# A change to a kernel

A Trainium2 kernel in Tile. Each change is traced through the code before it is run; then its result is given, and at the end why.

## The inputs

From the reference program:

~~~python
D_MODEL = 1024
BATCH = 1
SEQ = 512
DEPTH = 1
GRID_W = 64
CTX_LEN = 256
EPS = 1e-6
MLA_HEADS = 4
MLA_Q_LORA = 256
MLA_KV_LORA = 128
MLA_NOPE = 128
MLA_ROPE = 64
MLA_V = 128
MLA_WIDTH = MLA_HEADS * MLA_V
ROPE_BASE = 10000.0
ATTN_BLOCK = 128
HG_HEADS = 4
HG_K = 128
HG_V = 64
HG_WIDTH = HG_HEADS * HG_V
HG_CHUNK = 64
FN_GROUPS = 4
FN_GROUP_DIM = 64
FN_WIDTH = FN_GROUPS * FN_GROUP_DIM
MIX_WIDTH = MLA_WIDTH + HG_WIDTH + FN_WIDTH
FFN_HIDDEN = -(-8 * D_MODEL // (3 * 256)) * 256
O_CQ = 0
O_CKV = O_CQ + MLA_Q_LORA
O_KR = O_CKV + MLA_KV_LORA
O_HQ = O_KR + MLA_ROPE
O_HFF = O_HQ + HG_HEADS * HG_K
O_HFB = O_HFF + HG_HEADS * HG_K
O_HI = O_HFB + HG_HEADS * HG_K
O_HG = O_HI + HG_WIDTH
O_FN = O_HG + HG_WIDTH
IN_WIDTH = O_FN + FN_WIDTH
DEPTH_2 = 2
D_FF = 4 * D_MODEL
NORM_EPS = 1e-6
N_EVEN = (DEPTH_2 + 1) // 2
N_ODD = DEPTH_2 // 2
GDN_HEADS = 8
GDN_HEAD_DIM = 64
GDN_WIDTH = GDN_HEADS * GDN_HEAD_DIM
GDN_CONV = 4
GDN_CHUNK = 64
SC_CONV = 3
NSA_HEADS = 16
def setup_inputs(seed=0):
    out = dict(first_inputs(seed))
    for name, value in second_inputs(seed + 1).items():
        if name != "x":
            out[name + "_2"] = value
    return out
def setup_inputs(seed=0):
    import zlib
    import numpy as np
    out = dict(_drawn_inputs(seed))
    spreads = {}
    factors = {'norm1_g': 4.46,
     'q_norm_g': 8.0,
     'kv_norm_g': 8.0,
     'hg_norm_g': 7.572,
     'mix_norm_2': 38.477,
     'mlp_norm_2': 200.0,
     'final_norm_2': 190.141,
     'ev_o_norm_2': 200.0,
     'od_cmp_pos_2': 200.0,
     'norm2_g': 8.0,
     'od_cmp_k_w1_2': 23.272,
     'od_cmp_k_w2_2': 23.176,
     'od_w_in_2': 8.0,
     'od_cmp_v_w1_2': 8.0,
     'od_cmp_v_w2_2': 8.0,
     'od_w_out_2': 8.0}
    for name, (base, spread) in spreads.items():
        noise = np.random.default_rng([zlib.crc32(name.encode()), seed]).standard_normal(out[name].shape)
        drawn = base * np.exp(spread * noise) if base else spread * noise
        out[name] = jnp.asarray(drawn.astype(out[name].dtype))
    for name, factor in factors.items():
        out[name] = (out[name] * factor).astype(out[name].dtype)
    return out
~~~

## The kernel

This version passes the check below. Parts that the changes do not touch are left out, as marked.

~~~python
import math
from contextlib import ExitStack
from itertools import islice
import concourse.bass as bass
import concourse.tile as tile
from concourse import mybir
F32 = mybir.dt.float32
F32R = mybir.dt.float32r
U32 = mybir.dt.uint32
I32 = mybir.dt.int32
AF = mybir.ActivationFunctionType
OP = mybir.AluOpType
# ... lines 13 to 45 left out
class Body:
# ... lines 47 to 53 left out
    def tags(self, **k):
        for n, bufs in k.items():
            self.pools[n] = self.pool(n, bufs)
# ... lines 57 to 59 left out
    def t(self, tag, shape, dtype=F32, name=None):
        return self.pools[tag].tile(list(shape), dtype, name=name or tag, tag=tag)
# ... lines 62 to 91 left out
    def wplan(self, items, n=1):
        self.todo = iter(items)
        self.ahead = [self.wraw(*next(self.todo)) for _ in range(n)]
# ... lines 95 to 111 left out
    def fm(self, *a, **k):
        for _ in self.fmg(*a, **k):
# ... lines 114 to 131 left out
                n += 1
                for e in list(self.lights):
                    if due(e):
                        light(e)
                while need and need not in self.done:
                    force()
            while self.lights:
                force()
    def tm(self, *a, **k):
        for _ in self.tmg(*a, **k):
            pass
    def tmg(self, out, W, h, rows, cols=slice(None), k0=0, last=True):
        wh, wl = W
        kt = wh.shape[1]
        for k in range(kt):
            self.mm3(out, h[0](k0 + k)[:, rows], h[1](k0 + k)[:, rows], wh[:, k, cols], wl[:, k, cols],
                     k0 + k == 0, last and k == kt - 1)
            if k % 2:
                yield
    def parts(self, hi, lo, n):
        return [lambda k: hi[k // n][:, k % n], lambda k: lo[k // n][:, k % n]]
    def rsq(self, ss, n, v, r, a):
        nc = self.nc
        nc.vector.tensor_scalar(v, ss, 1.0 / n, 1e-6, op0=OP.mult, op1=OP.add)
        nc.vector.tensor_scalar(r.bitcast(I32), v.bitcast(I32), -0.5, float(0x5f3759df), op0=OP.mult, op1=OP.add)
        for _ in range(3):
            nc.vector.tensor_tensor(a, r, r, OP.mult)
            nc.vector.scalar_tensor_tensor(a, v, -0.5, a, op0=OP.mult, op1=OP.mult)
            nc.vector.scalar_tensor_tensor(r, a, 1.5, r, op0=OP.add, op1=OP.mult)
        return r
    def rsq_sm(self, ss, n, w):
        t = self.prs.tile([128, 3, 8], F32, name="rs", tag="rs")
        return self.rsq(ss, n, *[t[:, i, :w] for i in range(3)])
    def by_token(self, out, sq, n=1, sel=None):
        w = sq(0).shape[1] // 128
        sel = self.ones[:, 0:1] if sel is None else sel
        c = sel.shape[1]
        for t in range(w):
            for k in range(n):
                self.nc.tensor.matmul(out[:, c * t:c * t + c], sq(k)[:, t * 128:t * 128 + 128], sel, start=k == 0, stop=k == n - 1)
        return out[:, :c * w]
    def spread(self, out, r, D, lhs=None):
        w = r.shape[1]
        lhs = self.ones if lhs is None else lhs
        self.nc.vector.tensor_tensor(D.rearrange("p (t i) -> p t i", t=w), self.ident[:, None, :].to_broadcast([128, w, 128]),
                                     r[:, :, None].to_broadcast([128, w, 128]), OP.mult)
        for o in range(0, 128 * w, 512):
            e = min(o + 512, 128 * w)
            self.nc.tensor.matmul(out[:, o:e], lhs, D[:, o:e], start=True, stop=True)
    def vcol(self, n, i=None):
        v, (o, w) = (self.vec, VEC[n]) if n in VEC else (self.vec2, VEC2[n])
        return v[:, o:o + w] if i is None else v[:, o + i:o + i + 1]
    def phase(self):
        st = ExitStack()
        self.es = st
        return st
    def run(self):
        with ExitStack() as es:
            self.es = es
            self.pools = {}
            self.pc = self.pool("cst", 1)
            self.praw = self.pool("raw", 3)
            self.phi = self.pool("whi", 2)
            self.plo = self.pool("wlo", 2)
            self.psm_ = self.pool("sm", 12)
            self.prs = self.pool("rs", 2)
            self.tags(s=12, w=5)
            for ph in (self.block1, self.ffn1, self.gdn, self.mlp0, self.nsa, self.mlp1):
                if ph == self.ffn1:
                    self.pn = self.pool("pn", 1)
                    self.vec2 = self.pn.tile([128, NV2], F32, name="vec2")
                    self.nc.sync.dma_start(self.vec2, self.I["vec2"])
                with self.phase():
                    self.pools.pop("pt", None)
                    ph()
                self.es = es
                if self.stop == ph.__name__:
                    return
    def block1(self):
        self.tags(hp0=3, hp1=3, o=4)
# ... lines 212 to 218 stand in the diff
            self.tags(s2=2)
            self.psum(b=2, bb=3)
            self.mla()
        self.es = outer
    def mod_piece(self, pm, g, k, half):
        nc = self.nc
        raw = self.praw.tile([128, 1024], F32, name="raw", tag="raw")
        c = g * 2048 + half * 1024
        nc.sync.dma_start(raw, self.I["w_mod"][k * 128:(k + 1) * 128, c:c + 1024])
        yield 6
        for j in range(2):
            q = 32 * (2 * half + j)
            nc.tensor.matmul(pm[q:q + 32, :], self.cs[:, k, :], raw[:, j * 512:(j + 1) * 512], start=k == 0, stop=k == 7)
        yield 1
    def mods(self):
        pm = self.bank2(name="pm")
        pm = [pm[:, :512], pm[:, 512:]]
        for g in (1, 2):
            for k in range(8):
                for half in range(2):
                    yield from self.mod_piece(pm[g - 1], g, k, half)
        self.mod1, self.mod2 = [self.mod_turn(pm[i], 1 + i) for i in range(2)]
    def mod_turn(self, pm, g):
        nc = self.nc
        sm = self.t("w", [128, 512], name="mods")
        nc.vector.tensor_copy(sm, pm)
        pt = self.bank((128, 4, 128), name="pmt")
        for a in range(4):
            nc.tensor.transpose(pt[:, a, :], sm[:, a * 128:(a + 1) * 128], self.ident)
        m = self.pc.tile([128, 4, 4, 2], F32, name=f"mod{g}")
        b = self.vcol("b_mod")[:, g * 16:(g + 1) * 16].rearrange("p (j a) -> p j a", j=4)
        for i in range(2):
            nc.vector.tensor_tensor(m[:, :, :, i], pt.rearrange("p a (j i) -> p j a i", j=4)[:, :, :, i], b, OP.add)
        return m.rearrange("p j a i -> p (j a) i")
    def start(self):
        nc, I = self.nc, self.I
        self.vec = self.pc.tile([128, NV], F32, name="vec")
        nc.sync.dma_start(self.vec, I["vec"])
        xt, ct = [self.t("s", [128, 4, 512]) for _ in range(2)], self.t("s", [128, 8, 256])
        for k in range(4):
            nc.sync.dma_start(xt[k // 2][:, 2 * (k % 2):2 * (k % 2) + 2], I["xT"][:, 2 * k:2 * k + 2])
        self.cs = self.p1.tile([128, 8, 32], F32, name="cs")
        nc.gpsimd.memset(self.cs, 0.0)
        nc.scalar.activation(self.cs[:, :, 0:2], self.vcol("cc").rearrange("p (k i) -> p k i", i=2), AF.Silu)
        cst = self.pc.tile([128, NCST], F32, name="cst")
        nc.sync.dma_start(cst, I["cst"])
        c = lambda n: cst[:, CST[n][0]:CST[n][0] + CST[n][1]]
        self.ident = c("ident")
        self.bones = c("bones")
        self.hgm = self.p1.tile([128, 2, 6, 32], F32, name="hgm")
        nc.sync.dma_start(self.hgm, I["hgm"])
        self.ones = self.pc.tile([128, 128], F32, name="ones")
        nc.gpsimd.memset(self.ones, 1.0)
        def mod_load(h):
            raw = [self.t("s", [128, 2, 2, 512], name="wmod") for _ in range(4)]
            for k in range(8):
                w = I["w_mod"][k * 128:(k + 1) * 128, :2048].rearrange("p (j c) -> p j c", j=2)
                nc.sync.dma_start(raw[k // 2][:, k % 2], w[:, :, 512 * h:512 * h + 512])
            return raw
        def mod_half(pm, raw, wait):
            for kk in range(4):
                for q in range(4):
                    nc.tensor.matmul(pm[32 * q:32 * q + 32], self.cs[:, 2 * kk + q // 2, :], raw[kk][:, q // 2, q % 2],
                                     start=kk == 0, stop=kk == 3)
                yield wait
        raw = [mod_load(0)]
        self.wplan(self.block1_weights(), 2)
        raw.append(mod_load(1))
        for k in range(2):
            nc.sync.dma_start(ct[:, 4 * k:4 * k + 4], I["cT"][:, 4 * k:4 * k + 4])
        def norm(src, n, eng, wait):
            sqs = self.t("s", [128, 4, 512], name="sq")
            acc = sqs[:, 2, :n]
            for k in range(8):
                sq = sqs[:, k % 2, :n] if k else acc
                nc.scalar.activation(sq, src(k), AF.Square)
                if k:
                    eng.tensor_tensor(acc, acc, sq, OP.add)
            yield wait
            bb = self.bank2(name="ss")
# ... lines 299 to 315 left out
        hx = [[self.t("s", [128, 4, 512], F32R, "hx") for _ in range(2)] for _ in range(2)]
# ... lines 317 to 343 left out
        def conditions():
# ... lines 345 to 347 left out
                if h == 0 and "xn" not in self.done:
                    yield "xn"
                modulate(0, range(4 * h, 4 * h + 4), lambda k: xt[k // 4][:, k % 4], self.hx)
                self.done.add(f"h{h}")
            hc = [self.t("s", [128, 8, 256], F32R, "hc") for _ in range(2)]
            self.hc = [lambda k, i=i: hc[i][:, k] for i in range(2)]
            yield from norm(lambda k: ct[:, k], 256, nc.vector, 20)
            modulate(1, range(8), lambda k: ct[:, k], self.hc)
            self.done.add("hc")
        return [tokens(), conditions()]
    def block1_weights(self):
        w_in, w_tm = [lambda a, b, n=n, s=s: [(n, i, *s) for i in range(a, b)] for n, s in (("w_in", (8, 128)), ("w_tm", (4, 256)))]
        return ([("w_q", i, 4, 256) for i in range(4)] + w_in(0, 4) + w_tm(0, 2) + w_in(4, 8) + w_in(12, 14) + w_in(8, 12) + w_tm(2, 4)
                + [("dft", i, 2, 512) for i in range(4)] + [("dftc", 0, 2, 128), ("w_fourier", 0, 2, 256)])
    def gate(self, d, m, z, F, zc, FC):
        nc = self.nc
        i = d * 4 + m
        for src, dst in ((z, F[:, :, m, :]), (zc, FC[:, :, m, :])):
            nc.scalar.activation(dst, src.rearrange("p (c t) -> p c t", t=128), AF.Sigmoid)
            nc.vector.tensor_scalar(dst, dst, self.lb[:, 1, i:i + 1], self.lb[:, 0, i:i + 1], op0=OP.mult, op1=OP.add)
    def block1_in(self, rest):
        nc = self.nc
        Vl = [self.t("V", [128, 3, 256]) for _ in range(2)]
        self.V = lambda c: Vl[c // 3][:, c % 3]
        self.oacc = [self.t("o", [128, 512]) for _ in range(2)]
        def gates(d):
            F, FC = self.t("s", [128, 4, 4, 128], name="F"), self.t("fc", [128, 2, 4, 128])
            for ms in ((0,), (1,), (2,), (3,)) if d else ((0, 1), (2,), (3,)):
                W, z = {}, {}
                for m in ms:
                    W[m], z[m] = self.wnext(), self.bank(name="z")
                    yield from self.fmg(z[m], W[m], 0, 128, self.hx)
                if ms[0] + d == 0:
                    yield "hc"
                for m in ms:
                    zc = self.bank(name="zc", tag="b" if d else f"hb{m % 2}")[:, :256]
                    yield from self.fmg(zc, W[m], 0, 128, self.hc)
                    self.gate(d, m, z[m], F, zc, FC)
            self.spawn(self.hg_direction(d, F, FC))
        def project(evac):
            z = self.bank(name="z")
            yield from self.fmg(z, self.wnext(), 0, 128, self.hx)
            evac(z)
        def token_major(ts, evac):
            W = [self.wnext() for i in range(2)]
            for t0 in range(0, len(ts), 2):
                z = [self.bank(name="zt")[:, :256] for _ in range(2)]
                for i in range(2):
                    for j, t in enumerate(ts[t0:t0 + 2]):
                        yield from self.tmg(z[j], W[i], self.hx if t < 4 else self.hc, slice((t % 4) * 128, (t % 4) * 128 + 128),
                                            k0=4 * i, last=i == 1)
                        if i:
                            evac(t, z[j])
        def heavy():
            self.Q = self.t("s", [128, 4, 4, 128], name="Q")
            z = [self.bank(name="z") for _ in range(2)] + [self.bank(name="z", tag=f"hb{i}") for i in range(2)]
            for i in range(2):
                yield f"h{i}"
                W = [self.wnext(None if i else nc.gpsimd) for _ in range(2)]
                for m in range(4):
                    yield from self.fmg(z[m], W[m // 2], m % 2 * 128, 128, self.hx, k0=4 * i, last=i == 1)
            for m in range(4):
                nc.scalar.activation(self.Q[:, :, m, :], z[m].rearrange("p (c t) -> p c t", t=128), AF.Silu)
            self.spawn(self.mods())
            yield from gates(0)
            yield from token_major((4, 5, 0, 1, 2, 3), lambda t, z: nc.vector.tensor_copy(self.V(t), z))
            yield from gates(1)
            self.sg = [self.t("o", [128, 512], name="sg") for _ in range(2)]
            for m in range(2):
                yield from project(lambda z: nc.scalar.activation(self.sg[m], z, AF.Silu))
            t = self.t("s", [128, 2, 768], name="ckv")
            self.ckv, self.kr = t[:, 0], t[:, 1]
            for m in range(2):
                W = self.wnext()
                z = self.bank2(name="z")
                yield from self.fmg(z[:, :512], W, 0, 128, self.hx)
                yield from self.fmg(z[:, 512:768], W, 0, 128, self.hc)
                nc.scalar.copy(t[:, m], z[:, :768])
            yield "d0"
            self.spawn(self.mla_keys())
# ... lines 428 to 434 stand in the diff
            yield from self.fourier()
        self.weave(heavy(), rest)
    def hg_levels(self, d, KB, QA, F, n, score):
        nc = self.nc
        Tm = F
        T1, Tr = [self.t(f"hp{d}", [128, n * 64], name="T") for _ in range(2)]
        off = 0
        for l in range(7):
            m = 1 << l
            if score is not None:
                yield from score(l)
            tv = Tm.rearrange("p (b two) -> p b two", two=2)
            nb = n * 64 // m
            kv = KB.rearrange("p (b two m) -> p b two m", two=2, m=m)
            tb = lambda i: tv[:, :, i:i + 1].to_broadcast([128, nb, m])
            nc.vector.tensor_tensor(kv[:, :, d], kv[:, :, d], tb(1 - d), OP.mult)
            if QA is not None:
                qv = QA.rearrange("p (b two m) -> p b two m", two=2, m=m)
                nc.gpsimd.tensor_tensor(qv[:, :, 1 - d], qv[:, :, 1 - d], tb(d), OP.mult)
            if l == 0:
                Tn = T1
            else:
                Tn = Tr[:, off:off + nb]
                off += nb
            nc.vector.tensor_tensor(Tn, tv[:, :, 0], tv[:, :, 1], OP.mult)
            Tm = Tn
        return Tm
    def hg_advance(self, d, KBc, V, Tc, S):
        nc = self.nc
        pt = self.bank((128, 4, 128), name="kbt", tag=f"hb{d}")
        for h in range(4):
            nc.tensor.transpose(pt[:, h], KBc[:, h], self.ident)
        kt = self.t(f"hw{d}", [128, 4, 128], name="kt")
        nc.scalar.copy(kt, pt)
        yield 2
        po = self.bank(name="su", tag=f"hb{d}")[:, :256].rearrange("p (h v) -> p h v", h=4)
        for h in range(4):
            nc.tensor.matmul(po[:, h], kt[:, h], V[:, h * 64:(h + 1) * 64], start=True, stop=True)
        N = self.t(f"st{d}", [128, 4, 64])
        if S is None:
            nc.vector.tensor_copy(N, po)
        else:
            nc.vector.tensor_tensor(N, S, Tc[:, :, None].to_broadcast([128, 4, 64]), OP.mult)
            nc.vector.tensor_tensor(N, N, po, OP.add)
        yield 2
        return N
    def hg_direction(self, d, F4, FC):
        nc = self.nc
        KC = self.t(f"hp{d}", [128, 2, 4, 128], name="KC")
        nc.vector.tensor_scalar(KC, FC, -1.0, 1.0, op0=OP.mult, op1=OP.add)
        flat = lambda a: a.rearrange("p c h t -> p (c h t)")
        Tt = (yield from self.hg_levels(d, flat(KC), None, flat(FC), 8, None)).rearrange("p (c h) -> p c h", c=2)
        yield 12
        S = None
        for c in ((0, 1), (1, 0))[d]:
            S = yield from self.hg_advance(d, KC[:, c], self.V(4 + c), Tt[:, c], S)
        F, Q = flat(F4), flat(self.Q)
        KB, QA = self.t("s", [128, 2048], name="KB"), self.t("s", [128, 2048], name="QA")
        nc.vector.tensor_scalar(KB, F, -1.0, 1.0, op0=OP.mult, op1=OP.add)
        nc.gpsimd.tensor_tensor(QA, Q, F, OP.mult)
        Sd, S5 = self.t(f"hw{d}", [128, 16, 32], name="Sd"), self.t(f"hw{d}", [128, 16, 32], name="S5")
        k3, q3, a3 = (a.rearrange("p (i t) -> p i t", t=128) for a in (KB, Q, QA))
        def within(l, q):
            ps = self.bank((128, 16, 32), name="sc", tag=f"hb{d}")
            for i in range(16):
                for b in range(4):
                    r = slice(32 * b, 32 * b + 32)
                    nc.tensor.matmul(ps[r, i], k3[:, i, r], q[:, i, r], start=True, stop=True)
                if i % 4 == 3:
                    yield 1
            mask = self.hgm[:, d, l + 1][:, None, :].to_broadcast([128, 16, 32])
            if l < 0:
                nc.vector.tensor_tensor(Sd, ps, mask, OP.mult)
            else:
                nc.vector.copy_predicated(Sd, mask.bitcast(U32), ps)
            yield 5
        h6, S6 = slice(64 * d, 64 * d + 64), []
        def score(l):
            if l < 5:
                yield from within(l, a3)
            elif l == 5:
# ... lines 516 to 535 left out
        for c in order:
# ... lines 537 to 548 left out
            for pr in range(2):
                for i in range(2):
                    h = 2 * pr + i
                    nc.tensor.matmul(po[64 * i:64 * i + 64, pr], self.V(c)[:, h * 64:h * 64 + 64], ST[:, h],
# ... lines 553 to 563 left out
            if c != order[-1]:
                S = yield from self.hg_advance(d, k3[:, cc], self.V(c), Tt[:, c], S)
        self.done.add(f"d{d}")
    def hg_read(self):
# ... lines 568 to 571 left out
        sq = [self.t("w", [128, 512], name="sq") for _ in range(2)]
# ... lines 573 to 589 left out
    def fourier(self):
        nc = self.nc
        AB = [[], []]
        for x in range(2):
# ... lines 594 to 596 left out
            ps = [self.bank(name="ab") for _ in range(2)]
            for kk in range(2):
                ch, cl = self.wnext(nc.gpsimd)
                for f in range(2):
                    fs = slice(f * 128, f * 128 + 128)
                    for k in range(2):
                        self.mm3(ps[f], self.zf[0][:, 2 * kk + k, fs], self.zf[1][:, 2 * kk + k, fs], ch[:, k], cl[:, k],
# ... lines 604 to 630 left out
    def mla_keys(self):
        nc = self.nc
        cos, sin = [self.t("w", [128, 512], name="tab") for _ in range(2)]
# ... lines 634 to 636 left out
        sq, D1 = [self.t("hp0", [128, 768], name="kvs") for _ in range(2)]
# ... lines 638 to 683 left out
    def mla(self):
        nc = self.nc
        kvn, q = self.kvn, self.qn
        mV = [self.t("s2", [128, 3, 512], name="mV") for _ in range(2)]
# ... lines 688 to 714 left out
        def heavy():
# ... lines 716 to 730 left out
            xT = [self.t("s", [128, 4, 512], name="xT") for _ in range(2)]
# ... lines 732 to 831 left out
    def h_tiles(self):
        t = [[self.t("s", [128, 4, 512], F32R, "h") for _ in range(2)] for _ in range(2)]
# ... lines 834 to 841 left out
    def mlp(self, groups, hidden, down, evac, first=None):
        def up(js, first=None):
            hid = [self.t("s", [128, 4, 512], F32R, "hid") for _ in range(2)]
# ... lines 845 to 875 left out
    def rB(self):
        for _ in self.rB_steps():
# ... lines 878 to 895 left out
    def ffn1(self):
# ... lines 897 to 902 left out
        def hidden(j, hi, lo):
            z = [self.bank(name="gu", tag="c") for _ in range(2)]
# ... lines 905 to 919 left out
        def first(hid):
            z = [[self.bank(name="gu", tag="c") for _ in range(2)] for _ in range(2)]
# ... lines 922 to 1162 left out
        kb, qs, qg = [self.t("t2", [128, 512], name=n) for n in ("kb", "qs", "qg")]
# ... lines 1164 to 1200 left out
    def inverse(self, hf):
# ... lines 1202 to 1204 left out
        L = [self.t("l", [128, 16, 32], name=n) for n in ("MC", "Y", "X", "V")]
        MC, Y, X, V = L
# ... lines 1207 to 1215 left out
        for l in range(1, 5):
# ... lines 1217 to 1219 left out
            for lhs, rhs in ((ML, X), (V, Y)):
# ... lines 1221 to 1226 left out
                if lhs is ML:
                    nc.scalar.copy(V, ps)
# ... lines 1229 to 1239 left out
        for c in range(2):
            r = q4[2 * c + 1]
            nc.scalar.copy(V[r], ps[r])
        yield 2
        ps = self.bank((128, 16, 32), name="lv", tag="lv")
        for s in range(16):
            for c in range(2):
                r = q4[2 * c + 1]
                nc.tensor.matmul(ps[q4[2 * c], s], V[r, s], Y[r, s], start=True, stop=True)
# ... lines 1249 to 1256 left out
        self.ke.append([X.rearrange("p s i -> p (s i)"), V.rearrange("p s i -> p (s i)")])
    def scan(self, hf):
# ... lines 1259 to 1293 left out
        S = self.t("S", [128, 2, 2, 64])
# ... lines 1295 to 1335 left out
    def readout(self, hf):
# ... lines 1337 to 1346 left out
        if not self.cat:
            self.cat += [self.t("s", [128, 4, 512], F32R, "cat") for _ in range(2)]
# ... lines 1349 to 1360 left out
    def short_conv(self, j):
        nc, cb = self.nc, self.cb
        if j == 0:
            cb += [self.t("s", [128, 4, 512], F32R, "cat") for _ in range(2)]
# ... lines 1365 to 1436 left out
    def nsa(self):
# ... lines 1438 to 1451 left out
        self.X = [self.t("s", [128, 4, 512], name="X2") for _ in range(2)]
        self.VA = [self.t("s", [128, 4, 4, 128], F32R, name="VA") for _ in range(2)]
# ... lines 1454 to 1506 left out
    def nsa_v(self, i):
        W = [self.wload("w_nv", 2 * i + j, 4, 256) for j in range(2)]
        for t in range(4):
# ... lines 1510 to 1514 left out
            V = self.VA[i][:, t]
            self.split(V[:, :, :64], V[:, :, 64:], v.rearrange("p (g d) -> p g d", g=4))
            self.done.add(f"v{i}{t}")
    def nsa_k(self, half, i):
        nc = self.nc
        if i == 0:
            self.KS += [self.t("s", [128, 2, 2, 512], F32R, name="KS") for _ in range(2)]
# ... lines 1522 to 1538 left out
    def nsa_units(self):
        nc = self.nc
        S, V = [], []
        for g in range(4):
            for j in range(2):
                for qt in range(4):
# ... lines 1545 to 1549 left out
                    V += [at + (blocks[i:i + 2], i == 0, i == len(blocks) - 2) for i in range(0, len(blocks), 2)]
        P, PT = {}, {}
        need = [max(i for i, s in enumerate(S) if s[:3] == v[:3] and any(b[0] in s[3] for b in v[3])) for v in V]
        ends = [max(i for i, v in enumerate(V) if s[:3] == v[:3] and any(b[0] in s[3] for b in v[3])) for s in S]
        def turn(n):
            g, j, qt, blocks = V[n][:4]
            pt = self.bank((128, 2, 2, 128), name="pt", tag="pt")
            PT[n] = [self.t("PT", [128, 2, 256], F32R) for _ in range(2)]
# ... lines 1558 to 1561 left out
        def values(n):
            g, j, qt, blocks, first, last = V[n]
# ... lines 1564 to 1589 left out
        for m in range(-4, len(V) + lag):
            if 0 <= m < len(V):
                turn(m)
            if m >= lag:
                g = V[m - lag][0]
# ... lines 1595 to 1598 left out
            while n < len(S) and (m >= -2 and n <= need[min(m + 2, len(V) - 1)] or n < 1.1 * (m + 6) and sum(e > m for e in ends[:n]) < 6):
# ... lines 1600 to 1640 left out
    def compress(self, X):
# ... lines 1642 to 1650 left out
        for i in range(2):
            pm = [self.bank((128, 4, 31), name="hid", tag="S") for _ in range(2)]
# ... lines 1653 to 1715 left out
    def nsa_scores(self, g, j, qt, br, heads, P):
# ... lines 1717 to 1720 left out
        S = self.bank((128, w, 512 // w), name="S", tag="S")
# ... lines 1722 to 1889 left out
~~~

## The check

Each version is built for the chip and then run in the instruction-level simulator with its race detector on. The run must end, and the outputs must be finite and agree with the reference within bounds. A version can fail by a data race, a semaphore race, a deadlock, NaN or inf, wrong values, a read of memory that it has not written, or a refusal by the build. The simulator fills memory that was never written with NaN and refuses most reads of bytes that still belong to an earlier tile. Tile gives a tile its slot at its first write; tiles of one tag take their slots in the order in which the code first writes them, while other ready work may be reordered; a deadlock over slots is found when the kernel is built.

## Change 1, to the kernel above

~~~diff
--- before.py
+++ after.py
@@ -212,7 +212,7 @@
         self.p1 = self.pool("p1", 1)
         outer = self.es
         with self.phase():
-            self.tags(hw0=4, hw1=4, st0=3, st1=3, fc=2, V=2)
+            self.tags(hw0=4, hw1=4, st0=3, st1=3, fc=2, V=2, zf=1)
             self.psum(b=2, hb0=1, hb1=1, bb=2)
             self.block1_in(self.start())
         with self.phase():
@@ -428,7 +428,7 @@
             self.cq = self.t("s", [128, 4, 512], name="cq")
             for m in range(2):
                 yield from project(lambda z: nc.scalar.copy(self.cq[:, m], z))
-            zf = self.t("s", [128, 2, 4, 256], F32R, name="zf")
+            zf = self.t("zf", [128, 2, 4, 256], F32R)
             self.zf = [zf[:, 0], zf[:, 1]]
             yield from token_major(range(4), lambda t, z: self.split(self.zf[0][:, t], self.zf[1][:, t], z))
             self.spawn(self.mla_queries())
~~~

### Trace

1. The diff has two hunks.
 - Hunk 1, `self.tags(hw0=4, ..., V=2, zf=1)`: the first phase of `block1` gains an SBUF pool and tag `zf` with one slot. No PSUM or semaphore is named.
 - Hunk 2, `zf = self.t("zf", [128, 2, 4, 256], F32R)`: the same shape and dtype leaves tag `s` (12 slots) for the new tag. `self.zf` keeps its two views.

2. Does the tag exist when it is used, and is the name legal? `tags` does `self.pools[n] = self.pool(n, bufs)`, and `t` looks up `self.pools[tag]` with `name=name or tag`, so the tile is called `zf`. `heavy` runs inside `block1_in`, inside the `with self.phase()` that made the pool. The lookup succeeds.

3. Who writes zf before its first read? `token_major(range(4), ...)` calls `self.split(self.zf[0][:, t], self.zf[1][:, t], z)` for t = 0, 1, 2, 3. Each view is [128, 256], matching `z`, which is `[:, :256]`. Together the four trips fill [128, 4, 256] in both halves. `fourier` reads `self.zf[0][:, 2 * kk + k, fs]`; with kk and k in 0..1 that is index 0..3, and `fs` covers columns 0..255. Every printed read is of written bytes. The call `yield from self.fourier()` is still inside the phase, so the pool is alive.

4. Can one slot block? In the printed lines `zf` is allocated once, in `heavy`. No second tile of the tag waits for a release.

5. Does removing one tile from `s` upset its rotation? Later `s` tiles each need one fewer earlier release. `s` still has 12 slots and its remaining tiles keep their order. Nothing printed makes a later tile depend on zf occupying an `s` slot. No cycle follows.

6. Is there room? The new slot is 2 × 4 × 256 × 4 = 8192 bytes per partition. `s` keeps 12 slots, its maximum tile still being 4 × 512 × 4 = 8192 bytes, so nothing shrinks in exchange. Pools live during this phase, in bytes per partition:
 - `raw`: 3 × 4096 = 12288 (`[128, 1024]` F32).
 - `whi` and `wlo`: 2 × 4096 each, 16384 in all, for weights of 8 × 128, 4 × 256 or 2 × 512 elements at 4 bytes. Their allocation line is left out; four bytes is the reading that agrees with the F32R operands printed beside them.
 - `rs`: 2 × 96 = 192.
 - `s`: 12 × 8192 = 98304.
 - `w`: 5 × 2048 = 10240.
 - `hp0`, `hp1`: 6 × 4096 = 24576 (`KC` is 2 × 4 × 128).
 - `o`: 4 × 2048 = 8192.
 - `p1`: at least `cs` 1024 + `hgm` 1536 = 2560.
 - `hw0`, `hw1`: 8 × 2048 = 16384.
 - `st0`, `st1`: 6 × 1024 = 6144.
 - `fc`: 2 × 4096 = 8192.
 - `V`: 2 × 3072 = 6144.

7. These add to 209600. The `cst` pool adds at least `ones` 512, the identity inside `cst` 512, and `mod1`, `mod2` at 128 each, giving 210880. `vec`, the rest of `cst` and the 12 `sm` slots come on top with widths not printed.

8. The Trainium skill's SBUF page gives trn2 224 KiB active per partition, about 208 KiB usable after the 16 KiB descriptor scratch: about 212,800 bytes. Before the change the listed sum leaves about 1,900 bytes, into which the unprinted small tiles must fit, consistent with the code that passes. After it the listed sum is 210880 + 8192 = 219072, over by about 6,200 bytes before any unprinted tile.

9. Could pools be released to make room? `hw*`, `st*`, `fc`, `V` and `zf` belong to one `with self.phase()` and coexist; `hp*`, `o` and `p1` belong to the enclosing phase, and `s`, `w`, `raw` to `run`. `pn` and `s2` come later and are not counted. No printed line closes a counted pool early, so the overlap stands.

10. Forecast: data flow, lifetime and slot order hold under steps 2 to 5. The space total does not: the added 8 KiB slot passes the usable partition on every schedule, found at allocation before anything runs. The remaining doubt is the unprinted width of the weight pools. A build refusal for lack of SBUF is expected.

Verdict before the run: the build refuses it (chance of passing: 10 in 100).

### Result

The version was refused by the build.

~~~text
ValueError: Not enough space for pool "zf" with 8 kb per partition, max_allocated=0 in MemoryType.SB. There was 0.21875 kb per partition left
  Pool allocated at kernel.py:53
  line 1887, in kernel: Body(tc, I, O).run()
  line 189, in run: with ExitStack() as es:
~~~

## Trying a fix

Steps 6 to 8 found this fault: pool "zf" asks 8 kb and 0.21875 kb, 224 bytes, was left. A repair can house zf outside `s` without a new pool. Two 4096-byte halves fit the two `fc` slots, whose `FC` tiles are used up earlier.

~~~diff
--- before.py
+++ after.py
@@ -213,5 +213,5 @@
         outer = self.es
         with self.phase():
-            self.tags(hw0=4, hw1=4, st0=3, st1=3, fc=2, V=2, zf=1)
+            self.tags(hw0=4, hw1=4, st0=3, st1=3, fc=2, V=2)
             self.psum(b=2, hb0=1, hb1=1, bb=2)
             self.block1_in(self.start())
@@ -429,6 +429,5 @@
             for m in range(2):
                 yield from project(lambda z: nc.scalar.copy(self.cq[:, m], z))
-            zf = self.t("zf", [128, 2, 4, 256], F32R)
-            self.zf = [zf[:, 0], zf[:, 1]]
+            self.zf = [self.t("fc", [128, 4, 256], F32R, name="zf") for _ in range(2)]
             yield from token_major(range(4), lambda t, z: self.split(self.zf[0][:, t], self.zf[1][:, t], z))
             self.spawn(self.mla_queries())
~~~

The space total returns to that of the passing kernel, since 4 × 256 × 4 bytes equals an `FC` tile. The new risk is the wait of each half for the last read of an `FC`. `hg_direction` reads `FC` entirely before its first `yield`, and both directions are spawned well before zf. That direction 1 has taken its first step by then is likely, but rests on the left-out scheduling of `lights`. A hidden later user of `fc` is the other doubt. Chance of passing: 88 in 100.

The patched version passed the check.

The run confirms that zf can live outside `s` without a new pool, and that no deadlock, race or wrong value follows; the patched version was not run on a chip. The patch cures the fault for the check. It gives up the tag and slot of zf's own, so each half waits for the last use of an `FC` tile. That direction 1 had read its `FC` by then rested on left-out scheduling. No hunk was run alone.

## Why change 1 failed

The rule is Tile's: a pool holds its slots sized to the largest tile of the tag, and pools that are live together must fit in the partition together. Before the change zf shared one of the twelve slots of `s`, which other [128, 4, 512] F32 tiles size anyway, so it cost no space. Moving it out returns none.

On a chip. The build refuses this version, so no program exists and nothing reaches a chip.

The trace in hindsight. The forecast of a refusal was right, and steps 6 to 8 decided it. The listed 209600 recounts correctly, as does the margin of about 1,900 bytes before the change. With 224 bytes left, the unlisted tiles and any padding would take about 1,700 if that limit and list hold; that split is likely, not printed. Step 6 rested on a left-out allocation line for `whi` and `wlo`; the message settles the outcome, but only as a total, and the unprinted widths stay unknown. Steps 3 to 5 were not run for this version, since the build stopped at the allocation.

To carry over. When a tile moves from a shared tag to a new one, charge the new pool in full, subtract only what the old tag really gives back (a slot that it loses, or smaller slots where the moved tile alone set their size), and add up the pools live in that phase.
